# A change to a kernel

A Trainium2 kernel in Tile for eight cores. Each change is traced through the code before it is run; then its result is given, and at the end why.

## The inputs

From the reference program:

~~~python
D_MODEL = 2048
BATCH = 1
SEQ = 256
DEPTH = 1
SWA_Q_HEADS = 16
SWA_KV_HEADS = 2
SWA_HEAD_DIM = 64
SWA_WINDOW = 128
GDN_HEADS = 4
GDN_HEAD_DIM = 128
GDN_CONV = 4
GDN_CHUNK = 64
N_MEM = 256
XA_HEADS = 4
XA_HEAD_DIM = 128
D_FF = 4 * D_MODEL
N_BRANCH = 3
RMS_EPS = 1e-6
L2_EPS = 1e-6
SWA_Q_W = SWA_Q_HEADS * SWA_HEAD_DIM
SWA_KV_W = SWA_KV_HEADS * SWA_HEAD_DIM
GDN_W = GDN_HEADS * GDN_HEAD_DIM
XA_W = XA_HEADS * XA_HEAD_DIM
IN_SPLITS = (SWA_Q_W, SWA_KV_W, SWA_KV_W, 3 * GDN_W, GDN_HEADS, GDN_HEADS, GDN_W, XA_W, N_BRANCH * D_MODEL)
IN_WIDTH = sum(IN_SPLITS)
kernel_name = 'hybrid_swa_sink_gdn_memxattn_relu2_block'
_drawn_inputs = setup_float32
def setup_float32(seed: int = 0) -> dict:
    key = jax.random.key(0)
    ks = jax.random.split(key, 20)
    f32 = jnp.float32
    L, D = DEPTH, D_MODEL
    def nrm(k, shape, scale):
        return jax.random.normal(k, shape, f32) * scale
    x = nrm(ks[0], (BATCH, SEQ, D), 1.0)
    mem = nrm(ks[1], (BATCH, N_MEM, D), 1.0)
    g_mix = 1.0 + nrm(ks[2], (L, D), 0.02)
    w_in = nrm(ks[3], (L, D, IN_WIDTH), D ** -0.5)
    sinks = nrm(ks[4], (L, SWA_Q_HEADS), 0.5)
    conv_w = nrm(ks[5], (L, GDN_CONV, 3 * GDN_W), GDN_CONV ** -0.5)
    a_log = jnp.log(jax.random.uniform(ks[6], (L, GDN_HEADS), f32, 1.0, 16.0))
    dt = jnp.exp(jax.random.uniform(ks[7], (L, GDN_HEADS), f32, math.log(1e-3), math.log(1e-1)))
    dt_bias = dt + jnp.log(-jnp.expm1(-dt))
    gdn_norm_w = 1.0 + nrm(ks[8], (L, GDN_HEAD_DIM), 0.02)
    g_mem = 1.0 + nrm(ks[9], (L, D), 0.02)
    w_mem_kv = nrm(ks[10], (L, D, 2 * XA_W), D ** -0.5)
    w_swa_up = nrm(ks[11], (L, SWA_Q_W, D), SWA_Q_W ** -0.5)
    w_gdn_up = nrm(ks[12], (L, GDN_W, D), GDN_W ** -0.5)
    w_xa_up = nrm(ks[13], (L, XA_W, D), XA_W ** -0.5)
    w_out = nrm(ks[14], (L, D, D), D ** -0.5)
    g_mlp = 1.0 + nrm(ks[15], (L, D), 0.02)
    w_mlp_in = nrm(ks[16], (L, D, D_FF), D ** -0.5)
    w_mlp_out = nrm(ks[17], (L, D_FF, D), D_FF ** -0.5)
    g_final = 1.0 + nrm(ks[18], (D,), 0.02)
    return {'x': x, 'mem': mem, 'g_mix': g_mix, 'w_in': w_in, 'sinks': sinks, 'conv_w': conv_w,
            'a_log': a_log, 'dt_bias': dt_bias, 'gdn_norm_w': gdn_norm_w, 'g_mem': g_mem,
            'w_mem_kv': w_mem_kv, 'w_swa_up': w_swa_up, 'w_gdn_up': w_gdn_up, 'w_xa_up': w_xa_up,
            'w_out': w_out, 'g_mlp': g_mlp, 'w_mlp_in': w_mlp_in, 'w_mlp_out': w_mlp_out,
            'g_final': g_final}
def setup_float32(seed=0):
    import zlib
    import numpy as np
    out = dict(_drawn_inputs(seed))
    spreads = {}
    factors = {'g_mix': 4.746,
     'sinks': 200.0,
     'gdn_norm_w': 23.003,
     'g_mem': 36.314,
     'g_mlp': 13.191,
     'g_final': 22.861}
    for name, (base, spread) in spreads.items():
        noise = np.random.default_rng([zlib.crc32(name.encode()), seed]).standard_normal(out[name].shape)
        drawn = base * np.exp(spread * noise) if base else spread * noise
        out[name] = __import__('jax').numpy.asarray(drawn.astype(out[name].dtype))
    for name, factor in factors.items():
        out[name] = (out[name] * factor).astype(out[name].dtype)
    return out
def setup_inputs():
    return {k: jnp.asarray(v).astype(jnp.bfloat16) for k, v in setup_float32(0).items()}
~~~

## The kernel

This version passes the check below. Parts that the changes do not touch are left out, as marked.

~~~python
import numpy as np
import ml_dtypes
import concourse.bass as bass
from concourse import mybir
from concourse.kernels.custom_comms.mesh import tile_mesh_einops_device
BF = mybir.dt.bfloat16
F32 = mybir.dt.float32
F32R = mybir.dt.float32r
OP = mybir.AluOpType
AF = mybir.ActivationFunctionType
GROUPS = [list(range(8))]
EPS = 1e-6
# ... lines 13 to 16 left out
def _consts():
    i = np.arange(128)
    part, free = i[:, None], i[None, :]
    ident = (part == free)
# ... lines 21 to 30 left out
def kernel(tc, ins, outs):
    nc = tc.nc
    V, S, T, G, Y = nc.vector, nc.scalar, nc.tensor, nc.gpsimd, nc.sync
    pid = nc.partition_id()
    j2, hh, g4, i4 = pid // 2, pid % 2, pid // 4, pid % 4
# ... lines 36 to 44 left out
    with es:
        P0 = es.enter_context(tc.sbuf_pool(name="persist", bufs=1))
        PW = es.enter_context(tc.sbuf_pool(name="wide", bufs=NW))
        pt_cm = tc.sbuf_pool(name="temps", bufs=1)
        PT = pt_cm.__enter__()
        PS = es.enter_context(tc.psum_pool(name="psum", bufs=1))
        def ps_mm(shape, name):
            return PS.tile(shape, F32, name=name, tag="mm", bufs=4)
        def ps_g(shape, name, dt=F32):
            return PS.tile(shape, dt, name=name, tag="g", bufs=2)
        def ps_t(shape, name, dt=BF):
            return PS.tile(shape, dt, name=name, tag="t", bufs=2)
        def wide(name, dt=BF):
            n = 4096 if dt == BF else 2048
            return PW.tile([128, n], dt, name=name, tag="w8")
        def act(o, i, f, **kw):
            return S.activation(o, i, f, **kw)
# ... lines 62 to 66 left out
        def bulk(o, i):
            d = Y.dma_start(out=o, in_=i)
            if len(bulk_q) >= DEPTH:
                tc.add_manual_dep(d.ins, bulk_q[-DEPTH].ins.name, DEP, reason="bounded loads in flight")
            bulk_q.append(d)
            return d
        def pk(n, w=128):
            return pack[:, 128 * n:128 * n + w]
        ident = P0.tile([128, 128], BF, name="ident")
# ... lines 76 to 80 left out
        S.dma_start(out=vrow[0:16], in_=ins["g_mix"][0].rearrange("(k p) -> k p", p=128))
        S.dma_start(out=ident[:], in_=ident_d[:, :])
        Y.dma_start(out=xt[1], in_=ins["x"][0, 128:256])
        wg = wide("wg")[:].rearrange("p (k n) -> p k n", k=16)
        gcol = 1280 + i4 * 512 + g4 * 256 + ((i4 + 1) // 4) * 8
        for c in range(2):
            bulk(wg[:, 8 * c:8 * c + 8], w_in[:, 8 * c:8 * c + 8, bass.ds(gcol, 256)])
        S.preload_act_table_set("natural_log_exp_and_others")
        for m in range(3):
            G.dma_start(out=vrow2[4 * m:4 * m + 4], in_=ins["conv_w"][0, :, bass.ds(512 * m + j2 * 128, 128)])
        G.dma_start(out=vrow2[12:13], in_=ins["gdn_norm_w"][0:1])
        G.dma_start(out=vrow2[13:15], in_=ins["g_mlp"][0, bass.ds(pid * 256, 256)].rearrange("(k p) -> k p", p=128))
        adt = P0.tile([128, 2], BF, name="adt")
        G.dma_start(out=adt[:, 0:1], in_=ins["a_log"][0:1, bass.ds(j2, 1)].broadcast_to([128, 1]))
        G.dma_start(out=adt[:, 1:2], in_=ins["dt_bias"][0:1, bass.ds(j2, 1)].broadcast_to([128, 1]))
        sinkb = P0.tile([128, 2], BF, name="sinkb")
        G.dma_start(out=sinkb[:], in_=ins["sinks"][0:1, bass.ds(pid * 2, 2)].broadcast_to([128, 2]))
        gmem = P0.tile([128, 16], BF, name="gmem")
        G.dma_start(out=gmem[:], in_=ins["g_mem"][0].rearrange("(p k) -> p k", k=16))
        wab = P0.tile([128, 16, 8], BF, name="wab")
        Y.dma_start(out=wab[:], in_=w_in[:, :, 2816:2824])
        pack = P0.tile([128, 7 * 128 + 384], BF, name="pack")
        Y.dma_start(out=pack[:], in_=pack_d[:, :])
        mt_w = wide("mt")
        mt = [mt_w[:, 2048 * h:2048 * h + 2048] for h in range(2)]
        for h in range(2):
            bulk(mt[h], ins["mem"][0, 128 * h:128 * h + 128])
        wx = wide("wx")[:].rearrange("p (a k n) -> p a k n", a=2, k=16)
        wkv8, wqc = wx[:, 0], wx[:, 1]
        wgate0 = wide("wgate0")[:].rearrange("p (k n) -> p k n", k=16)
        def load_gate(b, t):
            return [bulk(t[:, 8 * c:8 * c + 8], w_in[:, 8 * c:8 * c + 8, bass.ds(3848 + 2048 * b + pid * 256, 256)])
                    for c in range(2)]
        load_gate(0, wgate0)
        bulk(wkv8, ins["w_mem_kv"][0].rearrange("(p k) n -> p k n", k=16))
        ws = wide("ws")[:].rearrange("p (a k n) -> p a k n", a=2, k=16)
        wsq, wskv = ws[:, 0], ws[:, 1]
        gs = PT.tile([128, 8, 132], BF, name="gs")
        G.memset(gs[:], 0.0)
        onesf = P0.tile([128, 128], F32, name="onesf")
        G.memset(onesf[:], 1.0)
        onesr = P0.tile([128, 128], F32R, name="onesr")
        G.tensor_copy(onesr[:], onesf[:])
        identf = P0.tile([128, 128], F32, name="identf")
        G.tensor_copy(identf[:], ident[:])
        upf = P0.tile([128, 128], F32, name="upf")
        G.tensor_copy(upf[:], pk(0))
        upr = P0.tile([128, 128], F32R, name="upr")
        G.tensor_copy(upr[:], pk(0))
        identr = P0.tile([128, 128], F32R, name="identr")
        G.tensor_copy(identr[:], ident[:])
        epsc = P0.tile([128, 2], F32, name="epsc")
        V.memset(epsc[:, 0:1], EPS)
        V.memset(epsc[:, 1:2], 4 * EPS)
        hmask = P0.tile([128, 2], F32, name="hmask")
        V.memset(hmask[:], 0.0)
        V.memset(hmask[:, bass.ds(hh, 1)], 1.0)
        ss = P0.tile([128, 4], F32, name="ss")
        rs = P0.tile([128, 4], F32, name="rs")
        ssm = P0.tile([128, 4], F32, name="ssm")
        kvr = wide("kvr", F32)[:].rearrange("p (r f) -> p r f", r=8)
        junk, junk2 = [kvr.rearrange("p r f -> p (r f)")[:, 1024 * i:1024 * i + 1024].bitcast(BF) for i in range(2)]
        def rstd(o, i, n):
            act(o, i, AF.Ln, scale=1.0 / n, bias=epsc[:, 0:1])
            act(o, o, AF.Exp, scale=-0.5)
        rbc = P0.tile([128, 2, 256], F32, name="rbc")
        vec = P0.tile([128, 48], F32, name="vec")
        xg = wide("xg")[:].rearrange("p (k n) -> p k n", k=16)
        xr = [wide(f"xr{q}", F32R)[:].rearrange("p (k n) -> p k n", k=8) for q in range(2)]
        def rowbcast(which, scale):
            p = ps_t([128, 2, 128], f"prb{which}", F32)
            d = P0.tile([128, 2, 128], F32R, name=f"diag{which}")
            for h in range(2):
                V.tensor_scalar(d[:, h], identf[:], scale[:, h:h + 1], None, OP.mult)
                T.matmul(p[:, h], onesr[:], d[:, h], start=True, stop=True)
            V.tensor_copy(rbc[:, which], p[:].rearrange("p h f -> p (h f)"))
        mt_t = {}
        wkvf = wide("wkvf", F32R)[:].rearrange("p (k n) -> p k n", k=16)
        wqcf = wide("wqcf", F32R)[:].rearrange("p (k n) -> p k n", k=16)
        mr = [wide(f"mr{q}", F32R)[:].rearrange("p (k n) -> p k n", k=8) for q in range(2)]
        ET = mybir.EngineType
        with tc.manual_schedule(engines={ET.PE, ET.DVE, ET.Activation}):
            warm = P0.tile([128, 512], BF, name="warm")
            V.memset(warm[:], 0.0)
            pwarm = ps_g([128, 512], "pwarm")
            for n in range(8):
                T.matmul(pwarm[:], warm[:, 0:128], warm[:], start=True, stop=True)
            vps = ps_t([128, 48], "vps", BF)
            T.transpose(vps[:, 0:16], vrow[:], ident[0:16, 0:16])
            V.tensor_copy(vec[:, 0:16], vps[:, 0:16])
            act(junk, xt[0], AF.Square, accum_out=ss[:, 0:1])
            act(junk, xt[1], AF.Square, accum_out=ss[:, 1:2])
            rstd(rs[:, 0:2], ss[:, 0:2], 2048)
            xtp = []
            for h in range(2):
                for q in range(2):
                    p = PS.tile([128, 8, 128], BF, name=f"xtp{h}{q}", tag="mm", bufs=4)
                    for k in range(8):
                        T.transpose(p[:, k], xt[h][:, 128 * (8 * q + k):128 * (8 * q + k) + 128], ident[:])
                    V.tensor_tensor(xg[:, 8 * q:8 * q + 8, 128 * h:128 * h + 128], p[:],
                                    vec[:, 8 * q:8 * q + 8].unsqueeze(2).broadcast_to([128, 8, 128]), OP.mult)
                    last_act = S.copy(xr[q][:, :, 128 * h:128 * h + 128], p[:])
            for c in range(4):
                act(junk[:, 0:1024], mt[c // 2][:, 1024 * (c % 2):1024 * (c % 2) + 1024], AF.Square, accum_out=ssm[:, c:c + 1])
            pg = [ps_g([128, 256], f"pg{hl}") for hl in range(2)]
            for q in range(2):
                for hl in range(2):
                    for k in range(8 * q, 8 * q + 8):
                        last_pg = T.matmul(pg[hl][:], wg[:, k, 128 * hl:128 * hl + 128], xg[:, k], start=k == 0, stop=k == 15)
            rowbcast(0, rs[:, 0:2])
            for hl in range(2):
                V.tensor_tensor(gs[:, 2 * hl, 3:131], pg[hl][:, 0:128], rbc[:, 0, 0:128], OP.mult)
                V.tensor_tensor(gs[:, 2 * hl + 1, 0:131], pg[hl][:, 125:256], rbc[:, 0, 125:256], OP.mult)
            last_dve = V.tensor_copy(gs[:, 4:8], gs[:, 0:4])
            vps2 = ps_t([128, 48], "vps2", BF)
            last_pe = T.transpose(vps2[:, 0:15], vrow2[0:15], ident[0:15, 0:15])
# ... lines 197 to 199 left out
        exchange(gr[:], gs[:], "a2a", rearrange="R p S f -> S p R f")
        wgate = [wgate0] + [wide(f"wgate{b}")[:].rearrange("p (k n) -> p k n", k=16) for b in range(1, 3)]
        d = bulk(wqc, w_in[:, :, bass.ds(3336 + j2 * 128, 128)])
        tc.add_manual_dep(d.ins, last_dve.ins.name, DEP, reason="behind the exchange")
        bulk(wsq, w_in[:, :, bass.ds(pid * 128, 128)])
        bulk(wskv[:, :, 0:64], w_in[:, :, bass.ds(1024 + g4 * 64, 64)])
        bulk(wskv[:, :, 64:128], w_in[:, :, bass.ds(1152 + g4 * 64, 64)])
        load_gate(1, wgate[1])
        load_gate(2, wgate[2])
        xo = P0.tile([128, 2, 256], BF, name="xo")
        for h in range(2):
            G.dma_start(out=xo[:, h], in_=ins["x"][0, 128 * h:128 * h + 128, bass.ds(pid * 256, 256)])
        wup = wide("wup")[:].rearrange("p (k n) -> p k n", k=16)
        kv = lambda n: ins[n][0].rearrange("(k p) n -> p k n", p=128)
        bulk(wup[:, 0:8], kv("w_swa_up")[:, :, bass.ds(pid * 256, 256)])
        bulk(wup[:, 12:16], kv("w_xa_up")[:, :, bass.ds(pid * 256, 256)])
        bulk(wup[:, 8:12], kv("w_gdn_up")[:, :, bass.ds(pid * 256, 256)])
        wout = wide("wout")[:].rearrange("p (k n) -> p k n", k=16)
        for c in range(2):
            bulk(wout[:, 8 * c:8 * c + 8], kv("w_out")[:, 8 * c:8 * c + 8, bass.ds(pid * 256, 256)])
        gf = P0.tile([128, 256], BF, name="gf")
        Y.dma_start(out=gf[:], in_=ins["g_final"][bass.ds(pid * 256, 256)].unsqueeze(0).broadcast_to([128, 256]))
        pool_anchor = [x for x in nc.cur_bb.bb.instructions if x.engine == ET.Pool][-1]
        with tc.issue_after(pool_anchor):
            for wd, wsrc, gv in ((wkvf, wkv8, gmem), (wqcf, wqc, vec)):
# ... lines 225 to 261 stand in the diff
        for h in range(2):
            for k in range(16):
                if h + k == 0:
                    with tc.issue_after(last_pe.ins):
                        T.matmul(pab[:, h], xg[:, k, 128 * h:128 * h + 128], wab[:, k], start=True, stop=False)
                else:
                    T.matmul(pab[:, h], xg[:, k, 128 * h:128 * h + 128], wab[:, k], start=k == 0, stop=k == 15)
        mtp = []
        for q in range(2):
            for h in range(2):
                p = PS.tile([128, 8, 128], BF, name=f"mtp{h}{q}", tag="mm", bufs=4)
                for k in range(8):
                    T.transpose(p[:, k], mt[h][:, 8 * q + k::16], ident[:])
                mtp.append(p)
        def mem_copy(q, eng, hs):
            for h in hs:
                for e in range(2):
                    eng(mr[q][:, 4 * e:4 * e + 4, 128 * h:128 * h + 128], mtp[2 * q + h][:, 4 * e:4 * e + 4])
        abs_ = PT.tile([128, 2, 8], F32, name="abs_")
        for h in range(2):
            V.tensor_scalar(abs_[:, h], pab[:, h], rs[:, h:h + 1], None, OP.mult)
        ab = PT.tile([128, 2], F32, name="ab")
        abf = abs_[:].rearrange("p h c -> p (h c)")
        V.tensor_copy(ab[:, 0:1], abf[:, bass.ds(hh * 8 + j2, 1)])
        V.tensor_copy(ab[:, 1:2], abf[:, bass.ds(hh * 8 + j2 + 4, 1)])
# ... lines 287 to 289 left out
        V.tensor_tensor(sc[:, 0:1], ab[:, 0:1], adf[:, 1:2], OP.add)
        stt(sc[:, 1:2], sc[:, 0:1], -1.0, sc[:, 0:1], OP.mult, OP.min)
        act(sc[:, 2:3], sc[:, 1:2], AF.Exp)
        act(sc[:, 3:4], sc[:, 2:3], AF.Ln, bias=1.0)
        act(sc[:, 4:5], adf[:, 0:1], AF.Exp)
        stt(sc[:, 5:6], sc[:, 0:1], 0.0, sc[:, 3:4], OP.max, OP.add)
        stt(sc[:, 6:7], sc[:, 5:6], -1.0, sc[:, 4:5], OP.mult, OP.mult)
        act(sc[:, 7:8], ab[:, 1:2], AF.Exp, scale=-1.0)
        act(sc[:, 7:8], sc[:, 7:8], AF.Ln, bias=1.0)
        act(sc[:, 8:9], sc[:, 7:8], AF.Exp, scale=-1.0)
# ... lines 300 to 303 left out
        pgc = ps_t([128, 257], "pgc", F32)
# ... lines 305 to 307 left out
        for c in range(12):
            V.tensor_scalar(dg[:, c], ident[:], vec[:, 32 + c:33 + c], None, OP.mult)
        mem_copy(0, S.copy, (0, 1))
        V.tensor_tensor(ss[:, 2:4], ssm[:, 0:4:2], ssm[:, 1:4:2], OP.add)
        rstd(rs[:, 2:4], ss[:, 2:4], 2048)
        gate(0, 0)
        fill(0.066 * 22)
        qk4 = PT.tile([128, 4, 132], BF, name="qk4")
        V.tensor_copy(qk4[:], gr[:, bass.ds(g4 * 4, 4)])
        cv = ps_g([128, 3, 128], "cv")
# ... lines 318 to 327 left out
        act(d1[:], d1[:], AF.Exp, scale=-1.0)
        act(dT[:], dT[:], AF.Exp)
# ... lines 330 to 339 left out
        act(th[:], cv[:], AF.Exp, scale=-1.0)
        act(th[:], th[:], AF.Ln, bias=1.0)
        act(th[:], th[:], AF.Exp, scale=-1.0)
# ... lines 343 to 345 left out
        act(sq[:], s2[:, 0:2], AF.Square)
        e1r = PT.tile([128, 128], F32, name="e1r")
        act(e1r[:], row[:, 0:128], AF.Exp)
        act(sc[:, 9:10], gc, AF.Exp)
# ... lines 350 to 355 stand in the diff
        kvT = PT.tile([128, 256], BF, name="kvT")
        def kv_done(p):
# ... lines 358 to 387 stand in the diff
        T.matmul(pkk[:], kh, qkh[:], start=True, stop=True)
        L4 = PT.tile([128, 4, 128], F32R, name="L4")
        kk = pkk[:, 1].unsqueeze(1).broadcast_to([128, 2, 128])
# ... lines 391 to 397 stand in the diff
            pq2 = ps_g([128, 3, 128], f"dq{n}")
            T.matmul(pq2[:, 2], A[:, 0], A[:, 1], start=True, stop=True)
            T.matmul(pq2[:, 0], A[:, 1], Q[:, 0], start=True, stop=True)
            T.matmul(pq2[:, 1], Q[:, 0], A[:, 1], start=True, stop=True)
            b4 = PT.tile([128, 128], F32R, name=f"b4{n}")
            S.copy(b4[:], pq2[:, 2])
            Q1 = PT.tile([128, 2, 128], F32R, name=f"q1{n}")
# ... lines 405 to 417 stand in the diff
        T.matmul(ps1[:, 1], L4[:, 0], L4[:, 1], start=True, stop=True)
        A2 = PT.tile([128, 2, 128], F32R, name="A2")
        S.copy(A2[:], ps1[:])
# ... lines 421 to 434 stand in the diff
        ps5 = ps_g([128, 4, 128], "ps5")
        T.matmul(ps5[:, 2], AB[:, 1], AB[:, 0], start=True, stop=True)
        T.matmul(ps5[:, 3], AB[:, 0], AB[:, 1], start=True, stop=True)
        T.matmul(ps5[:, 0], AB[:, 1], X8[:, 0], start=True, stop=True)
        T.matmul(ps5[:, 1], X8[:, 0], AB[:, 1], start=True, stop=True)
        A2b = PT.tile([128, 2, 128], F32R, name="A2b")
# ... lines 441 to 447 stand in the diff
        def kv_scale():
            V.tensor_scalar(uwr[:, 0], pkv[:, 0], beta, None, OP.mult)
# ... lines 450 to 456 stand in the diff
        PTt = PT.tile([128, 128], F32R, name="PTt")
# ... lines 458 to 469 stand in the diff
        act(zt[:], zt[:], AF.Exp, scale=-1.0)
        zs = PT.tile([128, 128], F32, name="zs")
        stt(zs[:], qk4[:, 3, 3:131], vec[:, 44:45], zt[:], OP.mult, OP.mult)
        psl = ps_g([128, 128], "psl")
        T.matmul(psl[:], kdec[:], uw[:, 0], start=True, stop=True)
        ssend = PT.tile([128, 128], BF, name="ssend")
        V.tensor_copy(ssend[:], psl[:])
        srecv = PT.tile([128, 8, 128], BF, name="srecv")
        exchange(srecv[:], ssend[:], "state", repeat="R p f -> S p R f")
        def out_start(po, n):
            osq = PT.tile([128, 128], F32R, name=f"osq{n}")
            act(osq[:], po[:], AF.Square)
            oz = PT.tile([128, 128], F32, name=f"oz{n}")
            V.tensor_tensor(oz[:], po[:], zs[:], OP.mult)
            return osq, oz
        def out_end(osq, oz, n):
            pos = ps_g([128, 128], f"pos{n}")
            pm = T.matmul(pos[:], onesr[:], osq[:], start=True, stop=True)
            orr = PT.tile([128, 128], F32, name=f"orr{n}")
            rstd(orr[:], pos[:], 128)
            V.tensor_tensor(sb[n][:], oz[:], orr[:], OP.mult)
            exchange(gb[n][:], sb[n][:], f"gdn{n}", repeat="R p f -> S p R f")
            return pm
# ... lines 493 to 566 stand in the diff
        V.tensor_tensor(wst[:, 3], skf, wst[:, 1], OP.subtract)
        sp = PT.tile([128, 2, 384], F32, name="sp")
        spn = PT.tile([128, 2, 384], BF, name="spn")
        cs = (slice(0, 128), slice(128, 384))
        for n in range(2):
            for a in range(2):
# ... lines 573 to 578 stand in the diff
            for a in range(2):
                i = 2 * n + a
                if a:
# ... lines 582 to 600 stand in the diff
                T.transpose(pst[:, 3 * a + t], spn[:, a, 128 * t:128 * t + 128], ident[:])
# ... lines 602 to 608 stand in the diff
            T.matmul(pso[r, 0:128], vt[:, 0], spt[:, 3 * a], start=True, stop=True)
# ... lines 610 to 632 stand in the diff
        def up(h):
            tk = slice(128 * h, 128 * h + 128)
            ms = PL.tile([128, 2, 128], BF, name=f"ms{h}")
            pa = ps_mm([128, 2, 128], f"pua{h}")
            pc = ps_t([128, 2, 128], f"puc{h}", F32)
            pb = ps_g([128, 2, 128], f"pub{h}")
# ... lines 639 to 645 stand in the diff
                c = slice(128 * m, 128 * m + 128)
                for k in range(4):
                    T.matmul(pc[:, m], wup[:, 12 + k, c], ga[:, 2 * k + h, 256:384], start=k == 0, stop=k == 3)
            tcx = PL.tile([128, 2, 128], F32, name=f"tcx{h}")
            V.tensor_tensor(tcx[:], tg[:, h, 2], pc[:], OP.mult)
            V.tensor_tensor(tb[:], tb[:], tcx[:], OP.add)
# ... lines 652 to 658 stand in the diff
            t = PL.tile([128, 8, 2, 128], BF, name=f"gm{h}")
# ... lines 660 to 667 stand in the diff
            p = ps_mm([128, 2, 128], f"pwo{h}")
# ... lines 669 to 676 stand in the diff
            act(hq[:], ht[:], AF.Square)
            t = PL.tile([128, 8, 2, 128], BF, name=f"g3{h}")
            exchange(t[:].rearrange("p r m f -> p r (m f)"), hs[:].rearrange("p m f -> p (m f)"), f"h{h}",
                     repeat="R p f -> S p R f")
            hqs.append(hq)
            g3.append(t)
            hT.append(ht)
        up(0)
        fill_all()
        up(1)
# ... lines 687 to 693 stand in the diff
                for e in range(2):
                    for k in range(16):
# ... lines 696 to 707 stand in the diff
                    rt = PL.tile([128, 4, 128], BF, name=f"rt{h}{c}")
                V.tensor_tensor(rt[:, 2 * (c % 2):2 * (c % 2) + 2], rl[:], p[:], OP.mult)
                if c % 2:
                    q = 2 * h + c // 2
                    exchange(rg[q].rearrange("p r m t -> p r (m t)"), rt[:].rearrange("p m t -> p (m t)"), f"act{q}",
                             repeat="R p f -> S p R f")
        hrow, hsum = [], []
        hst = PL.tile([128, 2, 2], F32, name="hst")
        for h in range(2):
            p = ps_t([128, 260], f"pht{h}", F32)
            for m in range(2):
                T.transpose(p[:, 128 * m:128 * m + 128], hT[h][:, m], identf[:])
            for m in range(2):
                T.matmul(p[:, 256:258], hqs[h][:, m], onesr[:, 0:2], start=m == 0, stop=m == 1)
            t = PL.tile([128, 256], F32, name=f"hrow{h}")
            S.copy(t[:], p[:, 0:256])
            V.tensor_copy(hst[:, h], p[:, 256:258])
            hrow.append(t)
        hsg = PL.tile([128, 8, 4], F32, name="hsg")
        exchange(hsg[:], hst[:].rearrange("p h c -> p (h c)"), "hsum", repeat="R p f -> S p R f")
        hss = PL.tile([128, 4], F32, name="hss")
        V.tensor_reduce(hss[:], hsg[:].rearrange("p r c -> p c r"), mybir.AxisListType.X, OP.add)
        V.tensor_scalar(hss[:], hss[:], 1.0 / 2048, EPS, OP.mult, OP.add)
        V.reciprocal(hss[:], hss[:])
        for h in range(2):
            po_ = ps_mm([128, 256], f"pmo{h}")
            n = 0
            for q in range(2):
                for r in range(8):
                    for m in range(4):
                        kk_ = 8 * r + 4 * q + m
                        T.matmul(po_[:], rg[2 * h + q][:, r, m], wmo[kk_ // 16][:, kk_ % 16], start=n == 0, stop=n == 63)
                        n += 1
            x2 = PL.tile([128, 256], F32, name=f"x2{h}")
            stt(x2[:], po_[:], hss[:, 2 * h:2 * h + 1], hrow[h][:], OP.mult, OP.add)
# ... lines 743 to 745 left out
            act(fj[:], x2[:], AF.Square, accum_out=fs[:, 2:3])
# ... lines 747 to 750 left out
            exchange(frb[:], fo[:], f"fin{h}", repeat="R p f -> S p R f")
            V.tensor_reduce(fs[:, 0:1], frb[:, :, 256:258], mybir.AxisListType.XY, OP.add)
# ... lines 753 to 755 left out
            act(ot[:, 5:8], frb[:, 5:8, 0:256], AF.Copy, scale=fs[:, 1:2])
            Y.dma_start(out=out[128 * h:128 * h + 128].rearrange("t (r f) -> t r f", r=8), in_=ot[:])
~~~

## The check

Each version is built for the chip and then run in the instruction-level simulator with its race detector on. The run must end, and the outputs must be finite and agree with the reference within bounds. A version can fail by a data race, a semaphore race, a deadlock, NaN or inf, wrong values, a read of memory that it has not written, or a refusal by the build. The simulator fills memory that was never written with NaN and refuses most reads of bytes that still belong to an earlier tile. Tile gives a tile its slot at its first write; tiles of one tag take their slots in the order in which the code first writes them, while other ready work may be reordered; a deadlock over slots is found when the kernel is built.

## Change 1, to the kernel above

~~~diff
--- before.py
+++ after.py
@@ -225,37 +225,60 @@
                 for c in range(4):
                     G.tensor_tensor(wd[:, 4 * c:4 * c + 4], wsrc[:, 4 * c:4 * c + 4],
                                     gv[:, 4 * c:4 * c + 4].unsqueeze(2).broadcast_to([128, 4, 128]), OP.mult)
-        queue = deque()
-        def fill(t):
+        queue, pend = deque(), deque()
+        held = [0]
+        ready = set()
+        def drain(n=1000):
+            while n > 0 and pend:
+                pend.popleft()()
+                n -= 1
+        def fill(t, n=0):
+            drain(n)
             while t > 0 and queue:
                 cost, go = queue.popleft()
                 go()
                 t -= cost
         def fill_all():
             fill(1e9)
-        def later(n, cost, alloc, mm, done):
+            drain()
+        def need(*names):
+            while not all(x in ready for x in names):
+                if queue:
+                    queue.popleft()[1]()
+                if not queue or len(pend) > 4:
+                    drain()
+        def later(n, cost, alloc, mm, stages, name=None):
             box = []
+            def free():
+                held[0] -= 1
             def step(k):
                 if k == 0:
+                    while held[0] >= 2:
+                        drain(1)
+                    held[0] += 1
                     box.append(alloc())
                 mm(box[0], k)
                 if k == n - 1:
-                    done(box[0])
+                    st = stages(box[0])
+                    pend.append(st[0])
+                    pend.append(free)
+                    pend.extend(st[1:])
+                    pend.append(lambda: ready.add(name))
             for k in range(n):
                 queue.append((cost, lambda k=k: step(k)))
         tg = P0.tile([128, 2, 3, 2, 128], BF, name="tg")
         def gate(h, b):
             tk = slice(128 * h, 128 * h + 128)
-            def done(p):
-                gt = P0.tile([128, 2, 128], F32, name=f"gt{h}{b}", tag="gt", bufs=2)
-                V.tensor_tensor(gt[:], p[:], rbc[:, 0, tk].unsqueeze(1).broadcast_to([128, 2, 128]), OP.mult)
-                V.tensor_scalar(gt[:], gt[:], -80.0, None, OP.max)
-                act(gt[:], gt[:], AF.Exp, scale=-1.0)
-                act(gt[:], gt[:], AF.Ln, bias=1.0)
-                act(tg[:, h, b], gt[:], AF.Exp, scale=-1.0)
+            def stages(p):
+                gt = P0.tile([128, 2, 128], F32, name=f"gt{h}{b}", tag="gt", bufs=3)
+                return [lambda: V.tensor_tensor(gt[:], p[:], rbc[:, 0, tk].unsqueeze(1).broadcast_to([128, 2, 128]), OP.mult),
+                        lambda: V.tensor_scalar(gt[:], gt[:], -80.0, None, OP.max),
+                        lambda: act(gt[:], gt[:], AF.Exp, scale=-1.0),
+                        lambda: act(gt[:], gt[:], AF.Ln, bias=1.0),
+                        lambda: act(tg[:, h, b], gt[:], AF.Exp, scale=-1.0)]
             later(32, 0.066, lambda: ps_mm([128, 2, 128], f"pgt{h}{b}"),
                   lambda p, n: T.matmul(p[:, n // 16], wgate[b][:, n % 16, 128 * (n // 16):128 * (n // 16) + 128], xg[:, n % 16, tk],
-                                        start=n % 16 == 0, stop=n % 16 == 15), done)
+                                        start=n % 16 == 0, stop=n % 16 == 15), stages)
         order = tc.manual_schedule(engines={ET.PE, ET.DVE, ET.Activation})
         order.__enter__()
         pab = ps_t([128, 2, 8], "pab", F32)
@@ -350,6 +373,7 @@
         V.tensor_tensor(sc[:, 10:11], sc[:, 9:10], beta, OP.mult)
         V.tensor_scalar(sc[:, 12:13], gc, row[:, 127:128], None, OP.subtract)
         act(sc[:, 13:14], sc[:, 12:13], AF.Exp, scale=-1.0)
+        diag1 = P0.tile([128, 2, 128], F32R, name="diag1")
         kvs = PT.tile([128, 256], F32, name="kvs")
         qc = PT.tile([128, 128], F32, name="qc")
         qT = PT.tile([128, 256], BF, name="qT")
@@ -358,30 +382,39 @@
             V.tensor_tensor(kvs[:], p[:], rbc[:, 1], OP.mult)
             exchange(kvr, kvs[:], "kv", repeat="R p f -> S p R f")
         gate(1, 0)
+        for h in range(2):
+            V.tensor_scalar(diag1[:, h], identf[:], rs[:, 2 + h:3 + h], None, OP.mult)
         mem_copy(1, V.tensor_copy, (0,))
-        mem_copy(1, S.copy, (1,))
-        fill_all()
+        fill(1e9)
         later(16, 0.131, lambda: ps_mm([128, 256], "pmk"),
-              lambda p, k: T.matmul(p[:], wkvf[:, k], mr[k // 8][:, k % 8], start=k == 0, stop=k == 15), kv_done)
+              lambda p, k: T.matmul(p[:], wkvf[:, k], mr[k // 8][:, k % 8], start=k == 0, stop=k == 15),
+              lambda p: [lambda: kv_done(p)], "kv")
+        later(16, 0.131, lambda: ps_mm([128, 256], "pq"),
+              lambda p, k: T.matmul(p[:], wsq[:, k], xg[:, k], start=k == 0, stop=k == 15),
+              lambda p: [lambda: V.tensor_tensor(qT[:], p[:], rbc[:, 0], OP.mult)], "qT")
+        later(16, 0.131, lambda: ps_mm([128, 256], "pkvs"),
+              lambda p, k: T.matmul(p[:], wskv[:, k], xg[:, k], start=k == 0, stop=k == 15),
+              lambda p: [lambda: V.tensor_tensor(kvT[:], p[:], rbc[:, 0], OP.mult)], "kvT")
         later(16, 0.066, lambda: ps_mm([128, 128], "pqc"),
               lambda p, k: T.matmul(p[:], wqcf[:, k], xr[k // 8][:, k % 8, bass.ds(hh * 128, 128)], start=k == 0, stop=k == 15),
-              lambda p: V.tensor_tensor(qc[:], p[:], rbc[:, 0, bass.ds(hh * 128, 128)], OP.mult))
-        later(16, 0.131, lambda: ps_mm([128, 256], "pq"),
-              lambda p, k: T.matmul(p[:], wsq[:, k], xg[:, k], start=k == 0, stop=k == 15),
-              lambda p: V.tensor_tensor(qT[:], p[:], rbc[:, 0], OP.mult))
-        later(16, 0.131, lambda: ps_mm([128, 256], "pkvs"),
-              lambda p, k: T.matmul(p[:], wskv[:, k], xg[:, k], start=k == 0, stop=k == 15),
-              lambda p: V.tensor_tensor(kvT[:], p[:], rbc[:, 0], OP.mult))
+              lambda p: [lambda: V.tensor_tensor(qc[:], p[:], rbc[:, 0, bass.ds(hh * 128, 128)], OP.mult)], "qc")
         gate(0, 1)
+        gate(0, 2)
+        gate(1, 1)
+        gate(1, 2)
         pss = ps_g([128, 2, 128], "pss")
         T.matmul(pss[:], onesr[:], sq[:], start=True, stop=True)
-        rowbcast(1, rs[:, 2:4])
+        prb1 = ps_t([128, 2, 128], "prb1", F32)
+        for h in range(2):
+            T.matmul(prb1[:, h], onesr[:], diag1[:, h], start=True, stop=True)
+        pend.appendleft(lambda: V.tensor_copy(rbc[:, 1], prb1[:].rearrange("p h f -> p (h f)")))
         rn = PT.tile([128, 2, 128], F32, name="rn")
         act(rn[:], pss[:], AF.Ln, bias=epsc[:, 0:1])
         act(rn[:], rn[:], AF.Exp, scale=-0.5)
+        mem_copy(1, S.copy, (1,))
         qkh = PT.tile([128, 2, 128], F32R, name="qkh")
         V.tensor_tensor(qkh[:], s2[:, 0:2], rn[:], OP.mult)
-        fill(1.3)
+        fill(0.8, 2)
         qh, kh = qkh[:, 0], qkh[:, 1]
         DSC = 128.0 ** -0.5
         pkk = ps_g([128, 2, 128], "pkk")
@@ -391,7 +424,7 @@
         V.tensor_tensor(L4[:, 0:2], kk, D4[:, 0:2], OP.mult)
         Q0 = PT.tile([128, 2, 128], F32R, name="Q0")
         V.tensor_tensor(Q0[:], identf[:].unsqueeze(1).broadcast_to([128, 2, 128]), L4[:, 0:2].bitcast(F32), OP.subtract)
-        fill(0.45)
+        fill(0.6, 2)
         def f32(t):
             return t.bitcast(F32)
         def double(n, A, Q, nf, extra=None):
@@ -405,13 +438,13 @@
             V.tensor_tensor(Q1[:], f32(Q[:]), pq2[:, 0:2], OP.add)
             if extra:
                 extra()
-            fill(nf)
+            fill(nf, 2)
             pq4 = ps_g([128, 2, 128], f"dr{n}")
             T.matmul(pq4[:, 0], b4[:], Q1[:, 0], start=True, stop=True)
             T.matmul(pq4[:, 1], Q1[:, 0], b4[:], start=True, stop=True)
             Q2 = PT.tile([128, 2, 128], F32R, name=f"q2{n}")
             V.tensor_tensor(Q2[:], f32(Q1[:]), pq4[:], OP.add)
-            fill(nf)
+            fill(nf, 2)
             return Q2
         ps1 = ps_g([128, 2, 128], "ps1")
         T.matmul(ps1[:, 0], L4[:, 1], L4[:, 0], start=True, stop=True)
@@ -421,14 +454,14 @@
         V.tensor_tensor(L4[:, 2:4], kk, D4[:, 2:4], OP.mult)
         qkt = PT.tile([128, 128], F32R, name="qkt")
         stt(qkt[:], pkk[:, 0], DSC, dTm[:], OP.mult, OP.mult)
-        fill(0.45)
-        X8 = double(0, A2, Q0, 0.5)
+        fill(0.6, 2)
+        X8 = double(0, A2, Q0, 0.6)
         ps4 = ps_g([128, 2, 128], "ps4")
         T.matmul(ps4[:, 0], X8[:, 1], L4[:, 2], start=True, stop=True)
         ps4_mm = T.matmul(ps4[:, 1], L4[:, 2], X8[:, 1], start=True, stop=True)
         AB = PT.tile([128, 2, 128], F32R, name="AB")
         S.copy(AB[:], ps4[:])
-        fill(0.3)
+        fill(0.6, 2)
         pkv = ps_t([128, 2, 128], "pkv", F32)
         T.transpose(pkv[:, 0], s2[:, 2], identf[:])
         T.transpose(pkv[:, 1], f32(kh), identf[:])
@@ -441,7 +474,7 @@
         S.copy(A2b[:], ps5[:, 2:4])
         Q0b = PT.tile([128, 2, 128], F32R, name="Q0b")
         V.tensor_tensor(Q0b[:], f32(X8[:]), ps5[:, 0:2], OP.subtract)
-        fill(0.45)
+        fill(0.6, 2)
         uwr = PT.tile([128, 2, 128], F32R, name="uwr")
         kdec = PT.tile([128, 128], F32R, name="kdec")
         qd = PT.tile([128, 128], F32, name="qd")
@@ -450,7 +483,7 @@
             V.tensor_scalar(uwr[:, 1], pkv[:, 1], sc[:, 10:11], None, OP.mult)
             V.tensor_scalar(kdec[:], pkv[:, 1], sc[:, 13:14], None, OP.mult)
             stt(qd[:], f32(qh), DSC, e1r[:], OP.mult, OP.mult)
-        X = double(1, A2b, Q0b, 0.5, kv_scale)
+        X = double(1, A2b, Q0b, 0.6, kv_scale)
         ps8 = ps_g([128, 3, 128], "ps8")
         T.matmul(ps8[:, 0], L4[:, 3], X[:, 1], start=True, stop=True)
         T.matmul(ps8[:, 1:3], X[:, 1], uwr[:], start=True, stop=True)
@@ -458,12 +491,12 @@
         S.copy(PTt[:], ps8[:, 0])
         w0 = PT.tile([128, 2, 128], F32R, name="w0")
         V.tensor_copy(w0[:], ps8[:, 1:3])
-        fill(0.5)
+        fill(0.6, 2)
         ps9 = ps_g([128, 2, 128], "ps9")
         T.matmul(ps9[:], PTt[:], w0[:], start=True, stop=True)
         uw = PT.tile([128, 2, 128], F32R, name="uw")
         V.tensor_tensor(uw[:], f32(w0[:]), ps9[:], OP.subtract)
-        fill(0.5)
+        fill(0.6, 2)
         zt = PT.tile([128, 128], F32, name="zt")
         act(zt[:], qk4[:, 3, 3:131], AF.Exp, scale=-1.0)
         act(zt[:], zt[:], AF.Ln, bias=1.0)
@@ -493,74 +526,44 @@
         gb = [P0.tile([128, 8, 128], BF, name=f"gb{h}") for h in range(2)]
         sb = [PT.tile([128, 128], BF, name=f"sb{h}") for h in range(2)]
         po0 = ps_g([128, 128], "po0")
-        T.matmul(po0[:], uw[:, 0], qkt[:], start=True, stop=True)
+        po0_mm = T.matmul(po0[:], uw[:, 0], qkt[:], start=True, stop=True)
         o0 = out_start(po0, 0)
         pqw = ps_g([128, 128], "pqw")
         T.matmul(pqw[:], uw[:, 1], qkt[:], start=True, stop=True)
         zz = PT.tile([128, 128], F32R, name="zz")
         V.tensor_tensor(zz[:], qd[:], pqw[:], OP.subtract)
-        fill(0.55)
-        out_end(*o0, 0)
-        fill(0.066 * 40)
-        sin = PT.tile([128, 128], F32R, name="sin")
-        with tc.high_priority():
-            sin_op = V.tensor_scalar(sin[:], srecv[:].rearrange("p r f -> p (r f)")[:, bass.ds(j2 * 256, 128)], hmask[:, 1:2], None, OP.mult)
-        po = ps_g([128, 128], "po")
-        T.matmul(po[:], uw[:, 0], qkt[:], start=True, stop=False)
-        T.matmul(po[:], sin[:], zz[:], start=False, stop=True)
-        o1 = out_start(po, 1)
-        fill(0.55)
-        pos1_mm = out_end(*o1, 1)
-        fill_all()
-        for b, h in ((2, 0), (1, 1), (2, 1)):
-            gate(h, b)
         kvrf = kvr.rearrange("p r f -> p (r f)")
         mk = PT.tile([128, 256], F32, name="mk")
         mvT = PT.tile([128, 256], F32, name="mvT")
-        with tc.issue_after(sin_op.ins):
-            V.tensor_copy(mk[:], kvrf[:, bass.ds(j2 * 256, 256)])
-            V.tensor_copy(mvT[:], kvrf[:, bass.ds(j2 * 256 + 1024, 256)])
+        kd = PT.tile([128, 256], BF, name="kd")
+        vt = PT.tile([128, 2, 64], BF, name="vt")
+        mv = PT.tile([128, 2, 128], BF, name="mv")
+        need("kvT", "qT")
         pkd = ps_t([128, 256], "pkd", F32)
         T.matmul(pkd[:], pack[0:64, 6 * 128:7 * 128], kvT[0:64], start=True, stop=True)
-        kd = PT.tile([128, 256], BF, name="kd")
         S.copy(kd[:], pkd[:])
-        pvt = ps_t([128, 2, 128], "pvt")
-        for t in range(2):
-            T.transpose(pvt[:, t], kvT[:, 128 * t:128 * t + 128], ident[:])
-        vt = PT.tile([128, 2, 64], BF, name="vt")
-        V.tensor_copy(vt[:], pvt[:, :, 64:128])
-        psx = ps_g([128, 256], "psx")
-        T.matmul(psx[:], qc[:], mk[:], start=True, stop=True)
-        pmv = ps_g([128, 2, 128], "pmv")
-        for t in range(2):
-            T.transpose(pmv[:, t], mvT[:, 128 * t:128 * t + 128], identf[:])
-        mv = PT.tile([128, 2, 128], BF, name="mv")
-        S.copy(mv[:], pmv[:])
+        V.tensor_copy(mk[:], kvrf[:, bass.ds(j2 * 256, 256)])
+        V.tensor_copy(mvT[:], kvrf[:, bass.ds(j2 * 256 + 1024, 256)])
+        fill(0.4)
+        out_end(*o0, 0)
         mask = pack[:, 7 * 128:7 * 128 + 384]
         pw = []
         for a in range(2):
             r = slice(64 * a, 64 * a + 64)
-            p = ps_t([128, 384], f"pw{a}", F32)
+            p = ps_mm([128, 384], f"pw{a}")
             T.matmul(p[:], ident[:], mask, start=True, stop=False)
             T.matmul(p[:, 128:384], qT[r, 128:256], kd[r, :], start=False, stop=False)
             T.matmul(p[:, 0:128], qT[r, 0:128], kd[r, 0:128], start=False, stop=True)
             pw.append(p)
-        fill(0.6)
-        XS = 128.0 ** -0.5
-        xst = PT.tile([128, 4], F32, name="xst")
-        V.tensor_reduce(xst[:, 0:1], psx[:], mybir.AxisListType.X, OP.max)
-        V.tensor_scalar(xst[:, 1:2], xst[:, 0:1], -XS, None, OP.mult)
-        xp = PT.tile([128, 256], F32, name="xp")
-        act(xp[:], psx[:], AF.Exp, scale=XS, bias=xst[:, 1:2], accum_out=xst[:, 2:3])
-        V.reciprocal(xst[:, 3:4], xst[:, 2:3])
-        xpn = PT.tile([128, 256], BF, name="xpn")
-        V.tensor_scalar(xpn[:], xp[:], xst[:, 3:4], None, OP.mult)
+        need("qc", "kv")
+        psx = ps_g([128, 256], "psx")
+        T.matmul(psx[:], qc[:], mk[:], start=True, stop=True)
         wst = PT.tile([128, 6, 4], F32, name="wst")
         for a in range(2):
             V.tensor_reduce(wst[:, 0, a:a + 1], pw[a][:, 0:128], mybir.AxisListType.X, OP.max)
             V.tensor_reduce(wst[:, 0, 2 + a:3 + a], pw[a][:, 128:384], mybir.AxisListType.X, OP.max)
         sk4 = PT.tile([128, 2, 2], F32, name="sk4")
-        sk_op = V.tensor_copy(sk4[:], sinkb[:].unsqueeze(1).broadcast_to([128, 2, 2]))
+        V.tensor_copy(sk4[:], sinkb[:].unsqueeze(1).broadcast_to([128, 2, 2]))
         skf = sk4[:].rearrange("p a b -> p (a b)")
         stt(wst[:, 1], wst[:, 0], 0.125, skf, OP.mult, OP.max)
         V.tensor_scalar(wst[:, 2], wst[:, 1], -1.0, None, OP.mult)
@@ -573,6 +576,27 @@
                 i = 2 * n + a
                 act(sp[:, a, cs[n]], pw[a][:, cs[n]], AF.Exp, scale=0.125, bias=wst[:, 2, i:i + 1], accum_out=wst[:, 4, i:i + 1])
         act(wst[:, 3], wst[:, 3], AF.Exp)
+        XS = 128.0 ** -0.5
+        xst = PT.tile([128, 4], F32, name="xst")
+        V.tensor_reduce(xst[:, 0:1], psx[:], mybir.AxisListType.X, OP.max)
+        V.tensor_scalar(xst[:, 1:2], xst[:, 0:1], -XS, None, OP.mult)
+        xp = PT.tile([128, 256], F32, name="xp")
+        act(xp[:], psx[:], AF.Exp, scale=XS, bias=xst[:, 1:2], accum_out=xst[:, 2:3])
+        pvt = ps_t([128, 2, 128], "pvt")
+        for t in range(2):
+            T.transpose(pvt[:, t], kvT[:, 128 * t:128 * t + 128], ident[:])
+        V.tensor_copy(vt[:], pvt[:, :, 64:128])
+        pmv = ps_t([128, 2, 128], "pmv", F32)
+        for t in range(2):
+            T.transpose(pmv[:, t], mvT[:, 128 * t:128 * t + 128], identf[:])
+        V.tensor_copy(mv[:], pmv[:])
+        sin = PT.tile([128, 128], F32R, name="sin")
+        sin_op = V.tensor_scalar(sin[:], srecv[:].rearrange("p r f -> p (r f)")[:, bass.ds(j2 * 256, 128)], hmask[:, 1:2], None, OP.mult)
+        fill(1.0)
+        po = ps_g([128, 128], "po")
+        T.matmul(po[:], uw[:, 0], qkt[:], start=True, stop=False)
+        T.matmul(po[:], sin[:], zz[:], start=False, stop=True)
+        o1 = out_start(po, 1)
         V.tensor_tensor(wst[:, 5], wst[:, 3], wst[:, 4], OP.add)
         V.reciprocal(wst[:, 5], wst[:, 5])
         for n in range(2):
@@ -582,19 +606,11 @@
                     act(spn[:, a, cs[n]], sp[:, a, cs[n]], AF.Copy, scale=wst[:, 5, i:i + 1])
                 else:
                     V.tensor_scalar(spn[:, a, cs[n]], sp[:, a, cs[n]], wst[:, 5, i:i + 1], None, OP.mult)
-        fill(0.066 * 32)
-        pxt = ps_g([128, 2, 128], "pxt", BF)
-        for t in range(2):
-            T.transpose(pxt[:, t], xpn[:, 128 * t:128 * t + 128], ident[:])
-        xpt = PT.tile([128, 2, 128], BF, name="xpt")
-        V.tensor_copy(xpt[:], pxt[:])
-        fill(0.6)
-        sa = PT.tile([128, 384], BF, name="sa")
-        pxo = ps_g([128, 128], "pxo")
-        for t in range(2):
-            T.matmul(pxo[:], mv[:, t], xpt[:, t], start=t == 0, stop=t == 1)
-        S.copy(sa[:, 256:384], pxo[:])
-        fill(0.7)
+        fill(0.5)
+        pos1_mm = out_end(*o1, 1)
+        V.reciprocal(xst[:, 3:4], xst[:, 2:3])
+        xpn = PT.tile([128, 256], BF, name="xpn")
+        V.tensor_scalar(xpn[:], xp[:], xst[:, 3:4], None, OP.mult)
         pst = ps_t([128, 6, 128], "pst")
         for a in range(2):
             for t in range(3):
@@ -602,7 +618,13 @@
         spt = PT.tile([128, 6, 128], BF, name="spt")
         S.copy(spt[:, 0:3], pst[:, 0:3])
         V.tensor_copy(spt[:, 3:6], pst[:, 3:6])
-        fill(0.55)
+        pxt = ps_g([128, 2, 128], "pxt", BF)
+        for t in range(2):
+            T.transpose(pxt[:, t], xpn[:, 128 * t:128 * t + 128], ident[:])
+        xpt = PT.tile([128, 2, 128], BF, name="xpt")
+        V.tensor_copy(xpt[:], pxt[:])
+        fill(0.3)
+        sa = PT.tile([128, 384], BF, name="sa")
         pso = ps_t([128, 256], "pso", F32)
         for a in range(2):
             r = slice(64 * a, 64 * a + 64)
@@ -610,23 +632,38 @@
             T.matmul(pso[r, 128:256], vt[:, 0], spt[:, 3 * a + 1], start=True, stop=False)
             T.matmul(pso[r, 128:256], vt[:, 1], spt[:, 3 * a + 2], start=False, stop=True)
         V.tensor_copy(sa[:, 0:256], pso[:])
+        pxo = ps_g([128, 128], "pxo")
+        for t in range(2):
+            pxo_mm = T.matmul(pxo[:], mv[:, t], xpt[:, t], start=t == 0, stop=t == 1)
+        S.copy(sa[:, 256:384], pxo[:])
         ga = wide("ga")[:, 0:3072].rearrange("p (r f) -> p r f", r=8)
         exchange(ga, sa[:], "attn", repeat="R p f -> S p R f")
-        fill(2.4)
+        drain()
+        fill(4.3)
+        drain()
         xres = P0.tile([128, 2, 2, 128], F32, name="xres")
         for h in range(2):
             p = ps_t([128, 2, 128], f"pxr{h}")
             for m in range(2):
                 T.transpose(p[:, m], xo[:, h, 128 * m:128 * m + 128], ident[:])
             S.copy(xres[:, h], p[:])
-        wmi = [wide(f"wmi{c}")[:].rearrange("p (k n) -> p k n", k=16) for c in range(4)]
-        def load_wmi(piece, after):
-            c, e = piece // 2, piece % 2
-            d = bulk(wmi[c][:, 8 * e:8 * e + 8], kv("w_mlp_in")[:, 8 * e:8 * e + 8, bass.ds(pid * 1024 + 256 * c, 256)])
+        wmi, wmo, rg = [None] * 4, [None] * 4, [None] * 4
+        def load(t, c, e, after):
+            src = kv("w_mlp_in")[:, 8 * e:8 * e + 8, bass.ds(pid * 1024 + 256 * c, 256)] if t is wmi else \
+                kv("w_mlp_out")[:, 16 * c + 8 * e:16 * c + 8 * e + 8, bass.ds(pid * 256, 256)]
+            d = bulk(t[c][:, 8 * e:8 * e + 8], src)
             tc.add_manual_dep(d.ins, after.ins.name, DEP, reason="between exchanges")
-        load_wmi(0, sin_op)
-        load_wmi(1, pos1_mm)
-        wmo = [wide(f"wmo{c}")[:].rearrange("p (k n) -> p k n", k=16) for c in range(4)]
+        for t, c in ((wmi, 0), (wmi, 1), (wmi, 2), (rg, 0), (wmi, 3), (wmo, 0), (wmo, 1), (wmo, 2), (wmo, 3), (rg, 1), (rg, 2), (rg, 3)):
+            n = "wmi" if t is wmi else "wmo" if t is wmo else "rg"
+            t[c] = wide(f"{n}{c}")[:].rearrange("p (k n) -> p k n", k=16)
+        pieces = deque((t, c, e) for t in (wmi, wmo) for c in range(4) for e in range(2))
+        def load_next(n, after):
+            for _ in range(n):
+                if pieces:
+                    load(*pieces.popleft(), after)
+        load_next(2, po0_mm)
+        load_next(2, pos1_mm)
+        load_next(2, pxo_mm)
         gm, hT, g3, hqs = [], [], [], []
         pt_cm.__exit__(None, None, None)
         PL = es.enter_context(tc.sbuf_pool(name="late", bufs=1, reuse_waits="tile"))
@@ -639,7 +676,7 @@
             for m in range(2):
                 c = slice(128 * m, 128 * m + 128)
                 for k in range(4):
-                    mb = T.matmul(pb[:, m], wup[:, 8 + k, c], gb[h][:, 2 * k + h], start=k == 0, stop=k == 3)
+                    T.matmul(pb[:, m], wup[:, 8 + k, c], gb[h][:, 2 * k + h], start=k == 0, stop=k == 3)
             tb = PL.tile([128, 2, 128], F32, name=f"tb{h}")
             V.tensor_tensor(tb[:], tg[:, h, 1], pb[:], OP.mult)
             for m in range(2):
@@ -652,7 +689,7 @@
             for m in range(2):
                 c = slice(128 * m, 128 * m + 128)
                 for k in range(8):
-                    T.matmul(pa[:, m], wup[:, k, c], ga[:, k, tk], start=k == 0, stop=k == 7)
+                    pa_mm = T.matmul(pa[:, m], wup[:, k, c], ga[:, k, tk], start=k == 0, stop=k == 7)
             ta = PL.tile([128, 2, 128], F32, name=f"ta{h}")
             V.tensor_tensor(ta[:], tg[:, h, 0], pa[:], OP.mult)
             V.tensor_tensor(ms[:], tb[:], ta[:], OP.add)
@@ -660,8 +697,7 @@
             exchange(t[:].rearrange("p r m f -> p r (m f)"), ms[:].rearrange("p m f -> p (m f)"), f"mrg{h}",
                      repeat="R p f -> S p R f")
             gm.append(t)
-            if h == 0:
-                load_wmi(2, mb)
+            load_next(2, pa_mm)
         def proj(h):
             ht = PL.tile([128, 2, 128], F32, name=f"hT{h}")
             hs = PL.tile([128, 2, 128], BF, name=f"hs{h}")
@@ -669,8 +705,7 @@
             for m in range(2):
                 for r in range(16):
                     mo = T.matmul(p[:, m], wout[:, r, 128 * m:128 * m + 128], gm[h][:, r // 2, r % 2], start=r == 0, stop=r == 15)
-            if h == 0:
-                load_wmi(3, mo)
+            load_next(2, mo)
             V.tensor_tensor(ht[:], p[:], xres[:, h], OP.add)
             V.tensor_tensor(hs[:, 0:2], ht[:], vec[:, 45:47].unsqueeze(2).broadcast_to([128, 2, 128]), OP.mult)
             hq = PL.tile([128, 2, 128], F32R, name=f"hq{h}")
@@ -687,7 +722,7 @@
         proj(0)
         proj(1)
         order.__exit__(None, None, None)
-        rg = [wide(f"rg{q}")[:].rearrange("p (r m t) -> p r m t", r=8, m=4) for q in range(4)]
+        rg = [t.rearrange("p k n -> p (k n)").rearrange("p (r m t) -> p r m t", r=8, m=4) for t in rg]
         for h in range(2):
             for c in range(4):
                 p = ps_mm([128, 2, 128], f"pmi{h}{c}")
@@ -696,12 +731,7 @@
                         mi = T.matmul(p[:, e], wmi[c][:, k, 128 * e:128 * e + 128], g3[h][:, k // 2, k % 2],
                                       start=k == 0, stop=k == 15)
                         if h + c + e + k == 0:
-                            for piece in range(4, 8):
-                                load_wmi(piece, mi)
-                            for cc in range(4):
-                                for f in range(2):
-                                    bulk(wmo[cc][:, 8 * f:8 * f + 8],
-                                         kv("w_mlp_out")[:, 16 * cc + 8 * f:16 * cc + 8 * f + 8, bass.ds(pid * 256, 256)])
+                            load_next(16, mi)
                 rl = PL.tile([128, 2, 128], F32, name=f"rl{h}{c}", tag="rl", bufs=2)
                 act(rl[:], p[:], AF.Relu)
                 if c % 2 == 0:
~~~

### Trace

1. The diff, in order.
- Queue code: adds `pend`, `held`, `ready`, `drain`, `need`. `later` takes a list of stages, and the tag `gt` goes from 2 to 3 buffers.
- `diag1` becomes a named P0 tile, written earlier. Half of `mem_copy(1, ...)` moves later.
- The `later` list is reordered: kv, q, kvs, qc, then four gates.
- `rowbcast(1, ...)` becomes `prb1` (tag t) with a deferred copy into `rbc[:, 1]`.
- Fill amounts change, with 2 stages drained per fill.
- The attention block is reordered: `mk`/`mvT` read before `sin`; `pw` moves from tag t to mm, and `pmv` from g to t; `issue_after(sin_op.ins)` goes.
- Weight loads become `load_next`. `rg` tiles are created early.

2. `rbc[:, 1]`: who writes it before `kv_done` reads it? `pend.appendleft(...)` puts the copy at the head of `pend`. The kv steps are queued just before, but no fill runs between `later(... "kv")` and the appendleft. The first drain is `fill(0.8, 2)`, so the copy is emitted first. `diag1` reads `rs[:, 2:4]`, written by `rstd(rs[:, 2:4], ...)` well above, and precedes the `prb1` matmuls. Closed.

3. `held` and the mm slots. `fill(1e9)` finishes gates (0,0) and (1,0). Neither is drained, so held = 2 and `pend` = 14 entries (stage, free, four stages, ready, twice). The appendleft makes 15. `fill(0.8, 2)` pops the rbc copy and gate 00's first stage; `pmk` step 0 sees held = 2 and pops `free`. Could `while held[0] >= 2: drain(1)` spin with `pend` empty? Steps run strictly in sequence, so at any step 0 every held tile is complete and has its `free` queued. It terminates.

4. Early mm slots on the in-order PE. The four `mtp` tiles hold all four. `pgt00` and `pgt10` need two back, and `mem_copy(0, S.copy, (0, 1))` precedes them. `pmk` needs the third, released by the DVE `mem_copy(1, ..., (0,))` before the fill. `pq` needs the fourth, read by `mem_copy(1, S.copy, (1,))`, emitted before `fill(0.8, 2)`. That copy follows `rn`, which needs only `pss`, an earlier matmul. It also completes `mr[1]` before `pmk` reads k = 8..15. No cycle.

5. Fills by hand. The first is 7 steps at 0.131; ten of 0.6 follow.
- Fill 3 completes kv at step 16, and pq step 0 drains to gate 10's `free`.
- Fill 6 emits `kv_done`, exchange included, and completes pq at step 32.
- Fill 8 emits qT.
- Fill 10 completes kvs at step 48 and runs 8 qc steps.
- Fill 11 emits kvT, completes qc and does 2 steps of gate 01. `pend` is then [ready kvT, qc, free, ready qc].

6. `need("kvT", "qT")`: kvT is not in `ready`. The loop pops gate 01 steps while `len(pend)` is 4. At its last step `pend` becomes 11 and all drains. Thus qT, kvT, qc and kv are emitted before `pkd`, `mk` and `psx`. Can `mk` precede the kv exchange in the code? No: `kv_done` is ahead in both FIFOs, so the tracked dependency on `kvr` exists and dropping `issue_after` loses only an ordering preference. `need("qc", "kv")` passes at once.

7. Does `up(0)` find `tg` written? Gate 02 takes 7 steps in `fill(0.4)`, 16 in `fill(1.0)`, 8 in `fill(0.5)`, total 31. `fill(0.3)` does its last and 4 of gate 11. Then 28 + 32 = 60 steps remain, 3.96 in cost, below 4.3. Gate 12 step 0 meets held = 2 and drains down to a `free`. The following `drain()` empties `pend`. Every `tg[:, h, b]` is written before the up phase, and no closure remains when `pt_cm` exits.

8. `pw` in tag mm. The order is pgt01, pgt02, pw0, pw1, pgt11, pgt12, pua0. At `pw1` only pgt02 and the two pw tiles are live, three of four. pgt11 starts after the Exp reads of `pw`. Each is [128, 384] fp32, 1536 bytes, inside a 2 KiB bank, which the Trainium skill gives as the limit for one matmul output.

9. Tags g and t, two slots each.
- g: po0, pqw, pos0, psx, po, pos1, pxt, pxo. pos0 needs po0's readers (`out_start`), psx needs `zz`, po needs `rstd` of pos0, pos1 needs psx's max and Exp, pxt needs `out_start(po, 1)`, pxo needs pos1's `rstd`. All are emitted earlier.
- t: prb1, pkv, pkd, pvt, pmv, pst, pso. pkd needs the rbc copy, pvt needs `kv_scale`, pmv needs `kd`, pst needs `vt`, pso needs `mv`. All earlier.
- The queued matmuls touch only mm banks. Their `start` flags cannot clear an open g or t group, since by the Trainium skill's PSUM page a first matmul clears only its own bank.

10. Operand checks. `mv` moves from ScalarE to VectorE, which may read PSUM. Each new VectorE stage has one PSUM tensor input (`p`) beside SBUF `rbc`. `xpn` follows `xst[:, 3:4]`; `sa` receives both parts before its exchange. `gt` with 3 buffers adds 1 KiB per partition.

11. Wide slots. Does `wide("rg0")` before wmi3 reserve a slot? Slots go at first write, and the first writes stay wmi0..3, wmo0..3, rg0..3, after `ga`. The `load_next` counts are 2+2+2, then up 2+2, proj 2+2, and the last 2 at the first `mi`: 16 pieces, wmo3 last, before any rg exchange. Do the early wmo loads block? After `fill(4.3)` every wgate, xg, xr, wkvf, wqcf, mr, ws, wx and kvr reader is emitted. NW is on a left-out line, but the live set then is wup, wout, ga plus eight, fewer than the tiles live together during the projections. No cycle appears.

12. Names. `mb`, `sk_op` and `load_wmi` have no remaining printed use. `rg` is rebound after `order.__exit__`; `load` compares only with `wmi`. `po0_mm`, `pxo_mm` and `pa_mm` are assigned before use.

13. Weighing. The riskiest new access is `mk` reading `kvr` ahead of `sin`; FIFO order through `need("kvT", "qT")` closes it. Next is `tg` in `up(0)`, closed by 3.96 < 4.3 and `drain()`. What remains is the left-out exchange body and total space. The forecast is a pass.

Verdict before the run: it passes the check (chance of passing: 80 in 100).

### Result

The version passed the check.

## Why change 1 passed

A near version read memory that it had not written, or went out of bounds:

~~~text
concourse.bass_interp.WorkerFailure: Worker process crashed during simulation: 4 (exit code 1)
Worker 4 raised RuntimeError: Attempt to read data for sbuf tensor qc_528 (id: 70) accessed memory that's uninitialized
~~~

From that version to this one (the hunks that bear on the fault; one other is left out):

~~~diff
--- before.py
+++ after.py
@@ -241,5 +242,11 @@
             fill(1e9)
             drain()
-        def later(n, cost, alloc, mm, stages):
+        def need(*names):
+            while not all(x in ready for x in names):
+                if queue:
+                    queue.popleft()[1]()
+                if not queue or len(pend) > 4:
+                    drain()
+        def later(n, cost, alloc, mm, stages, name=None):
             box = []
             def free():
@@ -257,4 +264,5 @@
                     pend.append(free)
                     pend.extend(st[1:])
+                    pend.append(lambda: ready.add(name))
             for k in range(n):
                 queue.append((cost, lambda k=k: step(k)))
@@ -381,14 +389,14 @@
         later(16, 0.131, lambda: ps_mm([128, 256], "pmk"),
               lambda p, k: T.matmul(p[:], wkvf[:, k], mr[k // 8][:, k % 8], start=k == 0, stop=k == 15),
-              lambda p: [lambda: kv_done(p)])
+              lambda p: [lambda: kv_done(p)], "kv")
         later(16, 0.131, lambda: ps_mm([128, 256], "pq"),
               lambda p, k: T.matmul(p[:], wsq[:, k], xg[:, k], start=k == 0, stop=k == 15),
-              lambda p: [lambda: V.tensor_tensor(qT[:], p[:], rbc[:, 0], OP.mult)])
+              lambda p: [lambda: V.tensor_tensor(qT[:], p[:], rbc[:, 0], OP.mult)], "qT")
         later(16, 0.131, lambda: ps_mm([128, 256], "pkvs"),
               lambda p, k: T.matmul(p[:], wskv[:, k], xg[:, k], start=k == 0, stop=k == 15),
-              lambda p: [lambda: V.tensor_tensor(kvT[:], p[:], rbc[:, 0], OP.mult)])
+              lambda p: [lambda: V.tensor_tensor(kvT[:], p[:], rbc[:, 0], OP.mult)], "kvT")
         later(16, 0.066, lambda: ps_mm([128, 128], "pqc"),
               lambda p, k: T.matmul(p[:], wqcf[:, k], xr[k // 8][:, k % 8, bass.ds(hh * 128, 128)], start=k == 0, stop=k == 15),
-              lambda p: [lambda: V.tensor_tensor(qc[:], p[:], rbc[:, 0, bass.ds(hh * 128, 128)], OP.mult)])
+              lambda p: [lambda: V.tensor_tensor(qc[:], p[:], rbc[:, 0, bass.ds(hh * 128, 128)], OP.mult)], "qc")
         gate(0, 1)
         gate(0, 2)
@@ -531,4 +539,5 @@
         vt = PT.tile([128, 2, 64], BF, name="vt")
         mv = PT.tile([128, 2, 128], BF, name="mv")
+        need("kvT", "qT")
         pkd = ps_t([128, 256], "pkd", F32)
         T.matmul(pkd[:], pack[0:64, 6 * 128:7 * 128], kvT[0:64], start=True, stop=True)
@@ -547,4 +556,5 @@
             T.matmul(p[:, 0:128], qT[r, 0:128], kd[r, 0:128], start=False, stop=True)
             pw.append(p)
+        need("qc", "kv")
         psx = ps_g([128, 256], "psx")
         T.matmul(psx[:], qc[:], mk[:], start=True, stop=True)
~~~

The weakest place is the matmul `T.matmul(psx[:], qc[:], mk[:], start=True, stop=True)`. `qc` is written by a closure that `later` puts in `pend`, and it becomes an instruction only when drained.

After the fill that follows `uw`, `pend` holds four entries: the kvT mark, the `qc` write, a free and the qc mark. `fill(0.4)` passes n=0, so it drains nothing by itself.

`need("kvT", "qT")` keeps this right. It pops the 30 remaining gate(0, 1) steps. The last step lifts `pend` to 11, and `drain()` emits everything, `qc` included. `need("qc", "kv")` just before `psx` makes that explicit and here passes at once.

The near version lacks both calls and the marks. Taking the other lines as identical, `pend` there ends as the `qc` write and a free. `fill(0.4)` runs 7 gate(0, 1) steps, reaching 9 of 32, so nothing drains. `psx` is then issued ahead of the write. The message names `qc_528` as uninitialized, which fits; the reader is not named, but the matmul into `psx` is the only printed read of `qc`.

The deciding rule is in the code, with the message: a queued closure writes nothing until it is called, and a read traced earlier has no writer to depend on.

On a chip. No chip run of this version is shown, and a pass in the simulator leaves that open.

The trace in hindsight. The forecast was right. Step 6 decided it: it ran `need` by hand, 4 entries growing to 11, and put the `qc` write before `psx`.

Three steps have a false part. Step 1 says that `diag1` "becomes a named P0 tile", but `rowbcast` already made it one under that name, and only the place of its write changes; its "2 stages drained per fill" holds only for the fills that pass 2. Step 10 says that each new VectorE stage has the PSUM input `p`, but a gate's `V.tensor_scalar(gt[:], gt[:], -80.0, None, OP.max)` reads only `gt` in SBUF. Step 7 says "Gate 12 step 0 meets held = 2 and drains down to a `free`". The `drain()` before `fill(4.3)` has already run gate(0, 2)'s free, so held is 1 there and nothing drains. The 60 steps, 3.96 and the closing `drain()` stand.

Step 13 ranked `mk` reading `kvr` highest; the near run points at `qc`, which step 6 covered.

Step 11 could not see NW, and it gave no count for its "fewer than the tiles live together". The pass settles slots and space, and the exchange body for the simulator only.

To carry over. When a change defers result writes into a queue of closures, run the queue by hand up to each reader and check that the write has been called by then, not merely that its matmuls have been issued.
